# A change to a kernel

A Trainium2 kernel in raw Bass. Each change is traced through the code before it is run; then its result is given, and at the end why.

## The inputs

From the reference program:

~~~python
D_MODEL = 1024
BATCH = 1
SEQ = 128
DEPTH = 2
DEC_BATCH = 1
DEC_SEQ = 128
PAST_LEN = 128
GRID_W = 64
GLA_HEADS = 4
GLA_DK = 64
GLA_DV = 128
GLA_KEY = GLA_HEADS * GLA_DK
GLA_VAL = GLA_HEADS * GLA_DV
GLA_GATE_RANK = 16
GLA_GATE_NORM = 16.0
GLA_CHUNK = 64
CONV_CH = 256
CONV_WIDTH = 31
NA_HEADS = 4
NA_HD = 64
NA_DIM = NA_HEADS * NA_HD
NA_WIN_ROWS = 8
NA_WIN_COLS = 16
NA_QBLOCK = 16
NA_KBLOCK = NA_QBLOCK + NA_WIN_COLS
MIX_WIDTH = GLA_VAL + CONV_CH + NA_DIM
IN_SPLITS = (GLA_KEY, GLA_KEY, GLA_VAL, GLA_VAL, 2 * GLA_GATE_RANK, 2 * CONV_CH, NA_DIM, NA_DIM, NA_DIM)
IN_WIDTH = 2 * GLA_KEY + 2 * GLA_VAL + 2 * GLA_GATE_RANK + 2 * CONV_CH + 3 * NA_DIM
N_EXPERTS = 64
TOP_K = 8
N_GROUPS = 8
TOPK_GROUPS = 4
EXPERT_DIM = 256
SHARED_DIM = 256
ROUTED_SCALE = 2.5
MOE_BLOCK = 128
EPS = 1e-6
kernel_name = 'hybrid_gla_conv_natten_moe_diffusion_step'
~~~

The reference program's inputs, by name, type and shape:

~~~text
x_prompt: float32 [1, 128, 1024]
x_sample: float32 [1, 128, 1024]
state_gla: float32 [1, 2, 2, 4, 64, 128]
cache_na_k: float32 [1, 2, 4, 128, 64]
cache_na_v: float32 [1, 2, 4, 128, 64]
c: float32 [1, 1024]
c_ctx: float32 [1024]
w_ada: float32 [2, 1024, 6144]
b_ada: float32 [2, 6144]
norm_mix: float32 [2, 1024]
norm_ffn: float32 [2, 1024]
w_in: float32 [2, 1024, 2848]
gla_w_gate: float32 [2, 2, 16, 256]
gla_b_gate: float32 [2, 2, 256]
gla_out_norm: float32 [2, 128]
conv_dw: float32 [2, 31, 256]
conv_dw_b: float32 [2, 256]
conv_ln_g: float32 [2, 256]
conv_ln_b: float32 [2, 256]
conv_pw: float32 [2, 256, 256]
na_q_norm: float32 [2, 64]
na_k_norm: float32 [2, 64]
na_rpb: float32 [2, 4, 15, 31]
w_out: float32 [2, 1024, 1024]
router_w: float32 [2, 1024, 64]
router_bias: float32 [2, 64]
exp_w_gate: float32 [2, 64, 1024, 256]
exp_w_up: float32 [2, 64, 1024, 256]
exp_w_down: float32 [2, 64, 256, 1024]
sh_w_gate: float32 [2, 1024, 256]
sh_w_up: float32 [2, 1024, 256]
sh_w_down: float32 [2, 256, 1024]
~~~

## The kernel

This version passes the check below. Parts that the changes do not touch are left out, as marked.

~~~python
import concourse.bass as bass
from concourse import mybir
F32 = mybir.dt.float32
BF16 = mybir.dt.bfloat16
I32 = mybir.dt.int32
U16 = mybir.dt.uint16
ALU = mybir.AluOpType
ACT = mybir.ActivationFunctionType
AX = mybir.AxisListType
P = 128
D = 1024
KT = D // P
DEPTH = 2
STREAMS = 2
# ... lines 15 to 30 left out
EXPERTS = 64
# ... lines 32 to 37 left out
EPS = 1e-6
LEVELS = 7
HALF = P // 2
NEVER = -1e30
RSQRT_SEED = float(0x5F3759DF)
RING = 4
SLOT = 3 * KT * FF
EXPERT_SLOTS = (2, 3, 0, 4, 1)
SLOTS = len(EXPERT_SLOTS)
ADA_CHUNKS = 12
ADA_FIRST = 4
IN_CHUNKS = [(1536, 544), (2080, 768), (0, 512), (512, 512), (1024, 512)]
I_CONV, I_NAX, I_QK, I_V, I_GG = range(5)
OUT_CHUNKS = 2
PRE_SLOTS = 3
ADA_LATER = ADA_CHUNKS - ADA_FIRST
ADA_MADE = [ADA_CHUNKS] * (DEPTH - 1) + [ADA_LATER]
def chunk_list(ada_chunks):
    chunks = [("in", I_CONV), ("in", I_NAX), ("ada", 0), ("in", I_QK), ("ada", 1), ("in", I_V), ("ada", 2), ("in", I_GG)]
    return chunks + [("ada", m) for m in range(3, ada_chunks)] + [("out", half) for half in range(OUT_CHUNKS)] + [("shared", 0)]
CHUNKS = [chunk_list(ada_chunks) for ada_chunks in ADA_MADE]
AT = [{chunk: n for n, chunk in enumerate(chunks)} for chunks in CHUNKS]
PRE = [len(chunks) for chunks in CHUNKS]
ADA_IN = 3
ADA_GLA = 5
I_LR = 0
UNITS_IN = [(I_CONV, 0, 2 * RANK, True, None)] + [(I_CONV, 2 * RANK + P * j, P, True, None) for j in range(4)]
UNITS_IN += [(I_NAX, c0, w, False, st) for st in range(STREAMS) for c0, w in ((0, 512), (512, 256))]
UNITS_IN += [(I_QK, P * j, P, True, None) for j in range(4)]
UNITS_IN += [(I_V, 0, 512, False, st) for st in range(STREAMS)]
UNITS_IN += [(I_GG, 0, 512, False, st) for st in range(STREAMS)]
FIRST_QK = 9
LAST_UNIT = [max(u for u, unit in enumerate(UNITS_IN) if unit[0] == c) for c in range(len(IN_CHUNKS))]
PROJ_BANKS = (6, 7)
MIX_BANKS = (4, 5, 6, 7)
FIRST_BANKS = (2, 3, 6, 7)
# ... lines 74 to 80 stand in the diff
          HALVES, FOUR, HALVES, UNEVEN, HALVES, UNEVEN, FOUR, HALVES, HALVES, UNEVEN, HALVES, FOUR]
PASSES = len(WIDTHS)
WIDE = [sum(ws.count(w) for ws in WIDTHS) for w in range(5)]
def placed():
    at = {w: sum(WIDE[w + 1:]) for w in range(1, 5)}
    experts = []
    for ws in WIDTHS:
        first = 0
        experts.append([])
        for w in ws:
            experts[-1].append((at[w], first, w))
            at[w] += 1
            first += w
    return experts
PLACED = placed()
LOADED = [(p, r) for p, experts in enumerate(PLACED) for r, first, w in experts]
EXPERT_PASS = [p for p, r in LOADED]
assert sorted(r for p, r in LOADED) == list(range(EXPERTS)) and all(sum(ws) == P // TILE for ws in WIDTHS)
LEFT_ROUNDS = 2
R_DW, R_DWB, R_LNG, R_LNB, R_ON, R_QN, R_KN, R_END = 0, 31, 32, 33, 34, 35, 36, 37
LASTING = """left_clear stored const_step x_loaded c_sig c_step y_out c_loaded const_set first_in0 first_in1 first_in2 first_in3
first_done first_kept matrices built x_done act_step dve_step""".split()
PER_LAYER = dict(
    chunk_in0=16 * 7, chunk_in1=16 * 6, chunk_in2=16 * 6, small_in=352, vec_in=128, norm_in=48, attn_in=160,
    shared_in=48, gate_in0=416, gate_in1=384, gate_in2=416, gate_in3=416, gate_in4=416, down_in0=208,
    down_in1=192, down_in2=208, down_in3=208, down_in4=208, ada_done=12, ada_kept=12, bias_in=64,
    square_done=5, mod_shown=2, mod_ready=2, diag_ready=4, hT_shown=8, hT_ready=8, vec_shown=1, vec_ready=1,
    proj_done=17, proj_kept=17, z_shown=2, la_log=2, la_ready=2, conv_sig=2, tap=62, conv_ready=1,
    convT_shown=1, ctok_ready=1, convB_shown=1, conv_neg=2, cact_ready=1, pw_shown=1, cat_conv=1, nq_ready=1,
    kco_ready=1, nT_shown=1, nT_ready=1, bias_ready=1, scores_shown=2, max_ready=2, p_exp=2, p_ready=1,
# ... lines 111 to 117 stand in the diff
    prompt_done=1, scattered=26,)
LEFT = """left_in left_base left_hot left_G left_Xs left_Xk left_gu left_silu left_act left_turned left_kept left_Ys
left_Yk left_done left_over""".split()
def rpb_window(rpb, layer, head, half):
    flat = rpb.rearrange("l h r c -> l (h r c)")
    first = head * RPB_HEAD + (WIN_ROWS - 2 + half) * RPB_COLS + (WIN_COLS - 1) - (GRID_W - 1)
    row = flat[layer, first:first + 1]
    ap = [list(d) for d in row.ap]
    return bass.AP(row.tensor, row.offset, [[1, GRID_W], [RPB_COLS, 2], [1, GRID_W]])
def expert_slot(e):
    return EXPERT_SLOTS[e % SLOTS]
def build(nc, A):
    def sb(name, shape, dt=F32):
        return nc.alloc_sbuf_tensor(name, shape, dt)
    s = {name: nc.alloc_semaphore(name) for name in LASTING + list(PER_LAYER) + LEFT}
    left_numbers = [s[name].num for name in LEFT]
    left_range = range(min(left_numbers), max(left_numbers) + 1)
    assert len(left_range) == len(LEFT)
    current = [0]
    def past(name):
        return PER_LAYER[name] * current[0]
    ring = sb("ring", [P, RING, SLOT])
    x = sb("x", [P, STREAMS, D])
    h = sb("h", [P, STREAMS, D])
    store = sb("store", [P, 5632])
    ada = store[:, 0:1536].rearrange("p (c n) -> p c n", c=ADA_CHUNKS)
    wr = store[:, 1536:2048].rearrange("p (k e) -> p k e", k=KT)
    wpw = store[:, 2048:2560].rearrange("p (c n) -> p c n", c=2)
    diag = store[:, 2560:2816].rearrange("p (s n) -> p s n", s=STREAMS)
    gains = store[0:2 * KT, 2816:2944]
    bias_rows = store[0:4 * ADA_FIRST, 2944:3072]
    hT = store[:, 3584:5632].rearrange("p (k n) -> p k n", k=KT)
    slot4_gate_up = store[:, ADA_FIRST * P:ADA_FIRST * P + 2 * KT * FF]
    work = sb("work", [P, 1536 + 5120])
    nax = work[:, 0:1536].rearrange("p (s n) -> p s n", s=STREAMS)
    mid = work[:, 1536:6656]
# ... lines 154 to 184 left out
    ones = sb("ones", [P, P])
    wanted = sb("wanted", [P, LEFT_ROUNDS * P])
    caps = sb("caps", [P, EXPERTS])
    route = sb("route", [P, 4 * EXPERTS + 1])
    expert_no = sb("expert_no", [P, EXPERTS])
# ... lines 190 to 217 left out
    X = hT[:, :, :].rearrange("p k n -> p (k n)").rearrange("p (b l n) -> p b l n", b=2, n=P)
# ... lines 219 to 227 left out
    hs = mid[:, 2048:5120].bitcast(BF16).rearrange("p (c s k n) -> p c s k n", c=3, s=STREAMS, k=KT)
    X_e = h[:, :, :].rearrange("p s (k n) -> p s k n", k=KT)
    h_by_k = X_e
    hTf = hT[:, :, :].rearrange("p k n -> p (k n)")
# ... lines 232 to 235 left out
    S = tmf[:, 384:640].rearrange("p (s n) -> p s n", s=STREAMS)
# ... lines 237 to 246 left out
    place = route[:, 0:128].rearrange("p (s e) -> p s e", s=2)
    load = naf[0:EXPERTS, 836:900]
# ... lines 249 to 251 left out
    own_load = naf[0:EXPERTS, 1092:1156]
    own_key = naf[0:EXPERTS, 1156:1220]
    keys = naf[0:EXPERTS, 1220:1284]
    order = naf[0:EXPERTS, 1284:1348]
    order_i = route[0:EXPERTS, 192:256].bitcast(mybir.dt.int32)
    load_rank = naf[0:EXPERTS, 1412:1413]
    sel = naf[:, 964:1092].rearrange("p (s e) -> p s e", s=2)
    rank, best = (naf[:, at:at + 16].rearrange("p (s n) -> p s n", s=2) for at in (656, 672))
    tot = naf[:, 688:690]
    ps = nc.alloc_psum_tensor("ps", [P, 8, 512], F32)
    def bank(b, lo=0, hi=512):
        return ps[:, b, lo:hi]
# ... lines 264 to 279 left out
    def ada_product(w, out):
        for kt in range(KT):
            for c in range(4):
                last = nc.tensor.matmul(out[32 * c:32 * (c + 1), :], cs[:, kt, :], w[:, kt, P * c:P * (c + 1)],
                                        start=(kt == 0), stop=(kt == KT - 1))
# ... lines 285 to 294 left out
    CONSTANTS = ((cs, 0.0), (ident, 0.0), (flip, 0.0), (pick, 0.0), (mf_wide, 1.0), (mb_wide, 1.0), (mall, 1.0), (suf, 1.0), (maskf, 1.0),
                 (maskb, 1.0), (maskr, 0.0), (tri8, 1.0), (s0, 0.0), (wg, 0.0), (lrT, 1.0), (hpad, 0.0),
                 (ones, 1.0)) + tuple(
                     (caps[:, sum(WIDE[w + 1:]):sum(WIDE[w:])], float(TILE * w)) for w in range(1, 5) if WIDE[w])
# ... lines 299 to 301 left out
    def pre_slot(n):
        return (n + current[0]) % PRE_SLOTS
    def pre_loaded(eng, n):
        earlier = sum(pre_slot(m) == pre_slot(n) for m in range(n + 1))
        eng.wait_ge(chunk_in[pre_slot(n)], past(f"chunk_in{pre_slot(n)}") + 16 * earlier)
# ... lines 307 to 316 left out
    def gate_up(slot, k):
        return slot_gate_up(slot).rearrange("p (a k n) -> p a k n", a=2, k=KT)[:, :, k, :]
    def down(slot, j, half):
        return slot_down(slot).rearrange("p (j n) -> p j n", j=2)[:, j, 512 * half:512 * (half + 1)]
    def chunk_used(eng, n):
        kind, i = CHUNKS[current[0]][n]
# ... lines 323 to 334 left out
    with nc.Block() as block:
        @block.sync
        def _(sp):
# ... lines 338 to 344 left out
            for layer in range(DEPTH):
                current[0] = layer
# ... lines 347 to 354 left out
                for n in range(PRE[layer]):
                    if n < PRE_SLOTS and layer == 0:
                        sp.wait_ge(s["first_done"], pre_slot(n) + 1)
                    elif n < PRE_SLOTS:
                        experts_done(pre_slot(n))
                        if pre_slot(n) == 0:
# ... lines 361 to 363 left out
                    slot = ring[:, pre_slot(n), :]
                    sem = chunk_in[pre_slot(n)]
                    kind, m = CHUNKS[layer][n]
                    if kind == "ada":
                        dma_in(sp, ada_weights(pre_slot(n)), ada_columns(layer, ADA_FIRST + m) if m < ADA_LATER else
# ... lines 369 to 377 left out
                    else:
                        load_gate_up(sp, pre_slot(n), [A[w][layer] for w in ("sh_w_gate", "sh_w_up")], s["shared_in"],
                                     "(k p) n -> p k n")
                        load_down(sp, pre_slot(n), A["sh_w_down"][layer], s["shared_in"])
# ... lines 382 to 418 left out
                sp.wait_ge(s["order_ready"], past("order_ready") + 1)
                def gate_up_free(k):
# ... lines 421 to 423 left out
                    elif slot in (1, 4):
                        sp.wait_ge(s["sh_gu"], past("sh_gu") + STREAMS)
# ... lines 426 to 429 left out
                    else:
                        chunk_used(sp, max(n for n in range(PRE[layer]) if pre_slot(n) == slot))
# ... lines 432 to 439 left out
                for p in range(PASSES):
                    wave = [k for k in range(EXPERTS) if EXPERT_PASS[k] == p]
                    e = {}
                    for k in wave:
                        r = LOADED[k][1]
                        e[k] = sp.value_load(order_i[0:1, r:r + 1], min_val=0, max_val=EXPERTS - 1)
# ... lines 446 to 457 left out
        def rsqrt_dve(link, ss, v, r0, t, r, scale):
            link(nc.vector.tensor_scalar(v, ss, scale, EPS, ALU.mult, ALU.add))
            link(nc.vector.tensor_scalar(r.bitcast(I32), v.bitcast(I32), -0.5, RSQRT_SEED, ALU.mult, ALU.add))
            nc.vector.tensor_scalar(r0, v, -0.5, None, ALU.mult)
            for _ in range(3):
                link(nc.vector.tensor_tensor(t, r, r, ALU.mult))
                link(nc.vector.tensor_tensor(t, t, r0, ALU.mult))
                link(nc.vector.scalar_tensor_tensor(out=r, in0=t, scalar=1.5, in1=r, op0=ALU.add, op1=ALU.mult))
        def numbers(k, part):
            at, n = ((0, 2), (20, 16), (10, 2), (100, 4), (120, 4), (140, 2))[k]
            return sm[:, at + n * part:at + n * (part + 1)]
# ... lines 469 to 477 left out
        def decayed(eng, tt, g):
# ... lines 479 to 483 left out
            for lv in range(LEVELS):
                w = P >> (lv + 1)
                for part, src in ((0, (k_, q_)[dr]), (1, (q_, k_)[dr])):
                    if lv == 0:
                        views = [X[:, dr, 0, w * part:w * (part + 1)], E[:, dr, part, 0, :], src[:, w * part:w * (part + 1)]]
                    else:
                        views = [t.rearrange("p (h b a r) -> p h b a r", h=2, a=2, r=w)[:, :, :, part, :]
                                 for t in (X[:, dr, lv, :], src)]
                        decay = E[:, dr, :, lv, :].rearrange("p h (b a r) -> p h b a r", a=2, r=w)[:, :, :, part, :]
# ... lines 493 to 501 left out
        def _(pe):
# ... lines 503 to 510 left out
            for layer in range(DEPTH):
                current[0] = layer
# ... lines 513 to 532 left out
                def turn_x(k, st):
                    pe.wait_ge(s["diag_ready"], past("diag_ready") + STREAMS * k + st + 1)
                    for kt in range(KT):
                        last = mm(bank(4 * st + kt // 4, P * (kt % 4), P * (kt % 4 + 1)), x[:, st, P * kt:P * (kt + 1)],
                                  diag[:, st, :], start=True, stop=True)
                        if kt % 4 == 3:
                            last.then_inc(s["hT_shown"], 1)
                def ada_step(m):
                    pre_loaded(pe, AT[current[0]]["ada", m])
# ... lines 542 to 545 left out
                    ada_product(ada_weights(pre_slot(AT[current[0]]["ada", m])), ada_bank(m)).then_inc(s["ada_done"], 1)
# ... lines 547 to 558 left out
                def project(c, units=None):
                    mine = [u for u, unit in enumerate(UNITS_IN) if unit[0] == c]
                    for u in mine if units is None else mine[units]:
                        if u == mine[0]:
                            pre_loaded(pe, AT[current[0]]["in", c])
# ... lines 564 to 567 left out
                        wt = ring[:, pre_slot(AT[current[0]]["in", c]), 0:KT * cw].rearrange("p (k n) -> p k n", k=KT)[:, :, c0:c0 + w]
                        b = PROJ_BANKS[u % len(PROJ_BANKS)]
                        if u == I_LR:
                            for i in range(LR_TILES[0][1]):
                                for j, (k0, k1) in enumerate(LR_TILES):
                                    if k0 + i < k1:
                                        last = mm(ps[w * j:w * (j + 1), b, 0:STREAMS * P], wt[:, k0 + i, :], hT[:, k0 + i, :],
                                                  start=(i == 0), stop=(k0 + i == k1 - 1))
                        for kt in range(0 if u == I_LR else KT):
                            if by_channel:
                                last = mm(ps[0:w, b, 0:STREAMS * P], wt[:, kt, :], hT[:, kt, :],
                                          start=(kt == 0), stop=(kt == KT - 1))
                            else:
                                last = mm(bank(b, 0, w), hT[:, kt, P * st:P * (st + 1)], wt[:, kt, :],
                                          start=(kt == 0), stop=(kt == KT - 1))
# ... lines 583 to 708 left out
                for e in range(2):
                    for a in range(PAIRS):
                        hh, i = 2 * a + e, 2 * e + a
                        c0 = 2 * HEADS * DK + DK * hh
                        out = ps[DK * e:DK * (e + 1), 2, :]
# ... lines 714 to 735 left out
                def mix(half, st, tiles):
                    w = ada_weights(pre_slot(AT[current[0]]["out", half]))
                    for kt in tiles:
                        last = mm(bank(MIX_BANKS[2 * half + st]), cat[:, kt, P * st:P * (st + 1)], w[:, kt, :],
                                  start=(kt == HEADS), stop=(kt == HEADS - 1))
# ... lines 741 to 744 left out
                pre_loaded(pe, AT[current[0]]["out", 0])
# ... lines 746 to 748 left out
                for dr in range(2):
                    for hh in range(HEADS):
                        last = mm(ps[0:DK, dr, DV * hh:DV * (hh + 1)], kd[:, dr, DK * hh:DK * (hh + 1)],
                                  v[:, 0, DV * hh:DV * (hh + 1)], start=True, stop=True)
                last.then_inc(s["st_shown"], 1)
                pre_loaded(pe, AT[current[0]]["out", 1])
                for st in range(STREAMS):
                    mix(1, st, range(HEADS, KT))
                pe.wait_ge(s["st_kept"], past("st_kept") + 1)
                for st in range(STREAMS):
                    pe.wait_ge(s["go_ready"], past("go_ready") + st + 1)
                    for hh in range(HEADS):
                        last = nc.tensor.transpose(bank(st, P * hh, P * (hh + 1)), gg[:, st, P * hh:P * (hh + 1)], ident[:])
                    last.then_inc(s["goT_shown"], 1)
                pe.wait_ge(s["bias_in"], past("bias_in") + 64)
                show_g1(0).then_inc(s["g1_shown"], 1)
                pe.wait_ge(s["cat_gla"], past("cat_gla") + STREAMS)
                show_g1(1).then_inc(s["g1_shown"], 1)
                for half in range(2):
                    mix(half, 0, range(HEADS)).then_inc(s["mix_shown"], 1)
                pe.wait_ge(s["g1_kept"], past("g1_kept") + 2)
                modulation(1, G1_BANKS[0])
                for half in range(2):
                    mix(half, 1, range(HEADS)).then_inc(s["mix_shown"], 1)
                def logits(st):
                    pe.wait_ge(s["hT_ready"], past("hT_ready") + 2 * STREAMS + 2 * (st + 1))
                    for kt in range(KT):
                        last = mm(bank(2 + 4 * st, 0, EXPERTS), hT[:, kt, P * st:P * (st + 1)], wr[:, kt, :],
                                  start=(kt == 0), stop=(kt == KT - 1))
                    last.then_inc(s["logits_shown"], 1)
                def turn_back(st):
                    for kt in range(KT):
                        last = nc.tensor.transpose(bank(H_BANKS[st][kt // 4], P * (kt % 4), P * (kt % 4 + 1)),
                                                   hT[:, kt, P * st:P * (st + 1)], ident[:])
                    last.then_inc(s["h_shown"], 1)
                pe.wait_ge(s["g1_kept"], past("g1_kept") + 4)
                turn_x(1, 0)
                logits(0)
                pe.wait_ge(s["mod_ready"], past("mod_ready") + 2)
                turn_x(1, 1)
# ... lines 789 to 795 stand in the diff
                            at, r = P * (2 * st + half), slice(32 * c, 32 * (c + 1))
# ... lines 797 to 837 stand in the diff
                        for st in range(STREAMS):
                            for part in range(3):
                                last = mm(bank(X_bank, P * k, P * (k + 1)), hs[:, part, st, KT // 2 * half + k, :],
                                          onehot[:, st],
                                          start=(st == 0 and part == 0), stop=(st == STREAMS - 1 and part == 2))
                    return last
                def tiles(p):
                    k0 = EXPERT_PASS.index(p)
                    return [(TILE * (first + i), expert_slot(k0 + c))
                            for c, (r, first, w) in enumerate(PLACED[p]) for i in range(w)]
                def gate_up_pass(b, tiles):
                    for kt in range(KT):
                        for first, slot in tiles:
                            last = mm(ps[first:first + TILE, 4, :], X_e[:, b, kt, first:first + TILE],
                                      gate_up(slot, kt), start=(kt == 0), stop=(kt == KT - 1))
                    return last
                def turn_weights():
                    for st in range(STREAMS):
                        nc.tensor.transpose(bank(5, FF + P * st, FF + P * (st + 1)),
                                            S[:, st], ident[:])
                def turn_acts():
                    a_in = acts[:, 0, :].rearrange("t (p j) -> t j p", j=2)
                    for j in range(2):
                        last = nc.tensor.transpose(bank(5, P * j, P * (j + 1)), a_in[:, j, :], ident[:])
                    return last
                def down_pass(tiles, half):
                    for j in range(2):
                        for first, slot in tiles:
                            last = mm(ps[first:first + TILE, 7, :], turn[:, P * j + first:P * j + first + TILE],
                                      down(slot, j, half), start=(j == 0), stop=(j == 1))
                    return last
                def scatter(streams=range(STREAMS)):
                    for st in streams:
                        for half in range(2):
                            last = mm(bank(2 * st + half), turn[:, FF + P * st:FF + P * (st + 1)],
                                      Y[:, 512 * half:512 * (half + 1)], start=False, stop=False, skip_group_check=True)
                    return last
                pe.wait_ge(s["G_ready"], past("G_ready") + 1)
                pe.wait_ge(s["hs3"], past("hs3") + STREAMS)
# ... lines 877 to 885 left out
                for st in range(STREAMS):
                    pe.wait_ge(s["sh_kept"], past("sh_kept") + st + 1)
                    for half in range(2):
                        for j in range(2):
                            last = mm(bank(2 * st + half), sh_actT[:, st, P * j:P * (j + 1)], down(shared, j, half),
                                      start=(j == 0), stop=False, skip_group_check=True)
                    last.then_inc(s["sh_done"], 1)
                for p in range(PASSES):
# ... lines 894 to 898 left out
                    gate_up_pass(q, tiles(p)).then_inc(s["gu_done"], 1)
# ... lines 900 to 912 left out
                    down_pass(tiles(p), 0).then_inc(s["Y_shown"], 1)
# ... lines 914 to 917 left out
                    down_pass(tiles(p), 1).then_inc(s["Y_shown"], 1)
# ... lines 919 to 956 left out
        def _(act):
# ... lines 958 to 967 left out
            def link(ins):
                count[0] += 1
                ins.then_inc(s["act_step"], 1)
                act.wait_ge(s["act_step"], count[0])
            for layer in range(DEPTH):
                current[0] = layer
                def two(b):
                    return ps[:, b:b + 2, :].rearrange("p b n -> p (b n)")
                def keep_hT(k, st):
                    act.wait_ge(s["hT_shown"], past("hT_shown") + 2 * (STREAMS * k + st) + 1)
                    act.wait_ge(s["mod_ready"], past("mod_ready") + k + 1)
                    for kt in range(KT // 2):
                        last = nc.scalar.activation(hT[:, kt, P * st:P * (st + 1)], bank(4 * st, P * kt, P * (kt + 1)),
                                                    ACT.Identity, scale=mod_scale[:, kt, st:st + 1],
                                                    bias=mod_shift[:, kt, st:st + 1])
# ... lines 983 to 995 left out
                def kept(u):
# ... lines 997 to 1000 left out
                    if u == 0:
                        last = nc.scalar.copy(lrT[0:LR_BIAS, :], ps[0:LR_BIAS, b, 0:STREAMS * P])
                    elif c == I_CONV:
                        last = nc.scalar.copy(ci[:, u - 1, :], wide)
                    elif c == I_QK and u < FIRST_QK + 2:
                        last = nc.scalar.mul(qT[:, u - FIRST_QK, :], wide, float(DK) ** -0.5)
# ... lines 1007 to 1013 left out
                def kept_all(c):
                    for u, unit in enumerate(UNITS_IN):
                        if unit[0] == c:
                            kept(u)
                for u in range(4):
                    kept(u)
# ... lines 1020 to 1022 left out
                kept(4)
# ... lines 1024 to 1062 left out
                kept(LAST_UNIT[I_GG] - 1)
                act.wait_ge(s["pw_shown"], past("pw_shown") + 1)
                nc.scalar.copy(cat[:, 4:6, :], bank(4).rearrange("p (o n) -> p o n", o=2)).then_inc(s["cat_conv"], 1)
                kept(LAST_UNIT[I_GG])
                act.wait_ge(s["pT_shown"], past("pT_shown") + 1)
                nc.scalar.copy(pT, ps[:, 1:4, :].rearrange("p b (i n) -> p (b i) n", n=P)).then_inc(s["pT_ready"], 1)
                keep_ada(3)
                for g in range(8):
# ... lines 1071 to 1076 left out
                    nc.scalar.activation(E[:, g % 2, :, 0:levels, :],
                                         ps[:, 0:2, 0:HALF * levels].rearrange("p b (l n) -> p b l n", n=HALF), ACT.Exp)\
# ... lines 1079 to 1095 left out
                nc.scalar.copy(hflat[0:DK, 0:1024], ps[0:DK, 0:2, :].rearrange("p b n -> p (b n)")).then_inc(s["st_kept"], 1)
# ... lines 1097 to 1101 left out
                for u in range(4):
# ... lines 1103 to 1105 left out
                    nc.scalar.copy(g1[u].rearrange("p (b n) -> p b n", b=2),
                                   ps[:, first:first + 2, 256 * half:256 * (half + 1)]).then_inc(s["g1_kept"], 1)
# ... lines 1108 to 1119 left out
                def score(st):
                    act.wait_ge(s["logits_shown"], past("logits_shown") + st + 1)
                    nc.scalar.activation(scores[:, st, :], bank(2 + 4 * st, 0, EXPERTS), ACT.Sigmoid)\
                      .then_inc(s["scored"], 1)
                def copy_h(st):
                    act.wait_ge(s["h_shown"], past("h_shown") + st + 1)
                    for half in range(2):
                        last = nc.scalar.copy(h_by_k[:, st, :, 64 * half:64 * (half + 1)],
                                              bank(H_BANKS[st][half]).rearrange("t (n k) -> t k n", k=KT))
                    last.then_inc(s["h_copied"], 1)
                def split_h(part, st):
                    return nc.scalar.copy(hs[:, part, st], h_by_k[:, st])
# ... lines 1132 to 1134 left out
                act.wait_ge(s["h_copied"], past("h_copied") + 1)
                split_h(0, 0).then_inc(s["hs1"], 1)
                copy_h(1)
                act.wait_ge(s["h_copied"], past("h_copied") + 2)
                split_h(0, 1).then_inc(s["hs1"], 1)
                for st in range(STREAMS):
                    act.wait_ge(s["rest1"], past("rest1") + st + 1)
                    split_h(1, st).then_inc(s["hs2"], 1)
                act.wait_ge(s["g2_shown"], past("g2_shown") + 1)
# ... lines 1144 to 1146 left out
                last.then_inc(s["g2_kept"], 1)
                act.wait_ge(s["tables_shown"], past("tables_shown") + 1)
                nc.scalar.copy(tables, ps[0:EXPERTS, 6, :].rearrange("p (a n) -> p a n", a=4)).then_inc(s["tables_kept"], 1)
                for st in range(STREAMS):
                    act.wait_ge(s["rest2"], past("rest2") + st + 1)
                    split_h(2, st).then_inc(s["hs3"], 1)
                for st in range(STREAMS):
                    act.wait_ge(s["sh_gu"], past("sh_gu") + st + 1)
# ... lines 1155 to 1180 left out
                with act.If(left_any > 0):
                    with act.Fori(0, EXPERTS) as k:
                        tokens = act.value_load(left_i[0:1, bass.ds(k, 1)], min_val=0, max_val=STREAMS * P)
                        for r in range(LEFT_ROUNDS):
                            m = k * LEFT_ROUNDS + r + 1
                            with act.If(tokens > P * r):
                                act.wait_ge(s["left_done"], m)
                                if r == 0:
                                    e = act.value_load(order_i[0:1, bass.ds(k, 1)], min_val=0, max_val=EXPERTS - 1)
# ... lines 1190 to 1208 left out
        def _(dve):
# ... lines 1210 to 1216 left out
            def link(ins):
                count[0] += 1
                ins.then_inc(s["dve_step"], 1)
                dve.wait_ge(s["dve_step"], count[0])
            for layer in range(DEPTH):
                current[0] = layer
                tt, ts, stt = nc.vector.tensor_tensor, nc.vector.tensor_scalar, nc.vector.scalar_tensor_tensor
                def two(b):
                    return ps[:, b:b + 2, :].rearrange("p b n -> p (b n)")
                tmflat = tm[:].rearrange("p l n -> p (l n)")
                def scale_shift(k, b):
# ... lines 1228 to 1231 left out
                    stt(out=mod_scale, in0=shown[:, 0], scalar=1.0,
                        in1=gain[:, KT * k:KT * (k + 1)].unsqueeze(2).broadcast_to([P, KT, STREAMS]), op0=ALU.add, op1=ALU.mult)
                    nc.vector.tensor_copy(mod_shift, shown[:, 1]).then_inc(s["mod_ready"], 1)
                def diagonal(st, r):
                    ts(diag[:, st, :], ident[:], r, None, ALU.mult).then_inc(s["diag_ready"], 1)
                def keep_hT(k, st):
                    dve.wait_ge(s["hT_shown"], past("hT_shown") + 2 * (STREAMS * k + st) + 2)
                    dve.wait_ge(s["mod_ready"], past("mod_ready") + k + 1)
                    for kt in range(KT // 2, KT):
                        at = P * (kt - KT // 2)
                        last = ts(hT[:, kt, P * st:P * (st + 1)], bank(4 * st + 1, at, at + P), mod_scale[:, kt, st:st + 1],
                                  mod_shift[:, kt, st:st + 1], ALU.mult, ALU.add)
# ... lines 1244 to 1249 left out
                link(nc.vector.tensor_reduce(numbers(N_IN, 0)[:, 1:2], hTf[:, D:2 * D], AX.X, ALU.add))
# ... lines 1251 to 1257 left out
                for st in range(STREAMS):
                    dve.wait_ge(s["la_log"], past("la_log") + st + 1)
                    z = la[:, st, :, :].rearrange("p a n -> p (a n)")
                    link(stt(out=z, in0=bank(st), scalar=0.0, in1=z, op0=ALU.min, op1=ALU.subtract))
                    ts(z, z, 1.0 / 16.0, None, ALU.mult).then_inc(s["la_ready"], 1)
# ... lines 1263 to 1267 left out
                for t in range(TAPS):
                    for c in range(2):
# ... lines 1270 to 1272 left out
                        if t == 0:
                            ins = ts(cacc[:, c, :, :], shifted, wt, vecT[:, c, R_DWB:R_DWB + 1], ALU.mult, ALU.add)
                        else:
                            dve.wait_ge(s["tap"], past("tap") + k - 1)
                            ins = stt(out=cacc[:, c, :, :], in0=shifted, scalar=wt, in1=cacc[:, c, :, :],
                                      op0=ALU.mult, op1=ALU.add)
# ... lines 1279 to 1283 left out
                link(nc.vector.tensor_reduce(numbers(N_QK, 0), sq.rearrange("p s (g d) -> p (s g) d", d=DK), AX.X, ALU.add))
                rsqrt_dve(link, *[numbers(N_QK, j) for j in range(5)], 1.0 / DK)
                r = numbers(N_QK, 4)
                link(ts(r.rearrange("p (s g) -> p s g", s=2)[:, :, 0:HEADS], r.rearrange("p (s g) -> p s g", s=2)[:, :, 0:HEADS],
                        float(DK) ** -0.5, None, ALU.mult))
# ... lines 1289 to 1295 left out
                link(nc.vector.tensor_reduce(conv_mean, tok, AX.X, ALU.add))
                link(ts(conv_mean, conv_mean, -1.0 / CONV_CH, None, ALU.mult))
                for st in range(STREAMS):
                    link(ts(cTok[:, st, :], tok[:, st, :], conv_mean[:, st:st + 1], None, ALU.add))
                link(tt(cSq, cTok, cTok, ALU.mult))
                link(nc.vector.tensor_reduce(numbers(N_CONV, 0), cSq, AX.X, ALU.add))
                rsqrt_dve(link, *[numbers(N_CONV, j) for j in range(5)], 1.0 / CONV_CH)
                for st in range(STREAMS):
                    last = ts(cTok[:, st, :], cTok[:, st, :], numbers(N_CONV, 4)[:, st:st + 1], None, ALU.mult)
# ... lines 1305 to 1308 left out
                for st in range(STREAMS):
                    dve.wait_ge(s["scores_shown"], past("scores_shown") + st + 1)
                    sc = (ps[:, 0:2, 0:256], ps[:, 2:4, :])[st].rearrange("p e (a k) -> p e a k", a=2)
                    link(nc.vector.tensor_reduce(mx[:, 4 * st:4 * st + 4].rearrange("p (e a) -> p e a", e=2), sc, AX.X,
                                                 ALU.max))
                    ts(mx[:, 4 * st:4 * st + 4], mx[:, 4 * st:4 * st + 4], -1.0, None, ALU.mult).then_inc(s["max_ready"], 1)
# ... lines 1315 to 1318 left out
                def combine(g):
# ... lines 1320 to 1323 left out
                    def shown(lv):
                        at = P * (lv % 4)
                        return ps[:, 4 + lv // 4:8:2, at:at + P]
# ... lines 1327 to 1347 left out
                for st in range(STREAMS):
# ... lines 1349 to 1359 left out
                    link(nc.vector.tensor_reduce(numbers(N_GLA + st, 0), t4, AX.X, ALU.add))
# ... lines 1361 to 1364 left out
                def mixed(st, half):
# ... lines 1366 to 1370 left out
                    tt(xs, xs, g1[u], ALU.add).then_inc(s["x_mid"], 1)
                def inverse_root(st):
                    dve.wait_ge(s["square_done"], past("square_done") + 1 + 2 * (st + 1))
                    n = [numbers(N_FFN, j)[:, st:st + 1] for j in range(5)]
                    link(tt(n[0], half_ss[:, 2 * st:2 * st + 1], half_ss[:, 2 * st + 1:2 * st + 2], ALU.add))
# ... lines 1376 to 1382 left out
                    mixed(1, half)
                keep_hT(1, 0)
                inverse_root(1)
                keep_hT(1, 1)
                dve.wait_ge(s["scored"], past("scored") + STREAMS)
                for st in range(STREAMS):
                    last = tt(biased[:, st, :], scores[:, st, :], rbias[:], ALU.add)
                link(last)
                for st in range(STREAMS):
                    for g in range(GROUPS):
                        last = nc.vector.max(top[:, st, g, :], biased[:, st, PER_GROUP * g:PER_GROUP * (g + 1)])
                link(last)
                link(tt(grp, top[:, :, :, 0], top[:, :, :, 1], ALU.add))
                other = grp.unsqueeze(2).broadcast_to([P, STREAMS, GROUPS, GROUPS])
                own = grp.unsqueeze(3).broadcast_to([P, STREAMS, GROUPS, GROUPS])
                earlier = tri8[:].unsqueeze(1).broadcast_to([P, STREAMS, GROUPS, GROUPS])
                link(tt(ties, other, own, ALU.is_equal))
                tt(beats, other, own, ALU.is_gt)
                link(tt(ties, ties, earlier, ALU.mult))
                link(tt(beats, beats, ties, ALU.add))
                link(nc.vector.tensor_reduce(rank, beats, AX.X, ALU.add))
                link(ts(rank, rank, TOP_GROUPS - 0.5, NEVER, ALU.is_gt, ALU.mult))
                bs = biased.rearrange("p s (g n) -> p s g n", n=PER_GROUP)
                link(tt(bs, bs, rank.unsqueeze(3).broadcast_to([P, STREAMS, GROUPS, PER_GROUP]), ALU.add))
                for st in range(STREAMS):
                    last = nc.vector.max(best[:, st, :], biased[:, st, :])
                link(last)
                for st in range(STREAMS):
                    last = nc.vector.match_replace(out=chosen[:, st, :], in_to_replace=best[:, st, :],
                                                   in_values=biased[:, st, :], imm_value=3 * NEVER)
                link(last)
                link(ts(sel, chosen, 2 * NEVER, None, ALU.is_lt))
                nc.vector.memset(sm[:, 177:178], 0.0).then_inc(s["chosen_ready"], 1)
                link(tt(chosen, sel, scores, ALU.mult))
                link(nc.vector.tensor_reduce(tot, chosen, AX.X, ALU.add))
                link(nc.vector.reciprocal(tot, tot))
# ... lines 1419 to 1456 stand in the diff
                        if out and out[-1][0] + out[-1][3] == r and out[-1][2] == w:
                            out[-1][3] += 1
                        else:
                            out.append([r, first, w, 1])
                    return [(r, TILE * first, TILE * w, n) for r, first, w, n in out]
                def spread(t, r, cap, n):
                    return t[:, :, r:r + n].unsqueeze(3).broadcast_to([P, STREAMS, n, cap])
                def onehot(out, p):
                    for r, first, cap, n in runs(p):
                        last = tt(out[:, :, first:first + n * cap].rearrange("p s (n c) -> p s n c", n=n),
                                  wanted[:, 0:cap].unsqueeze(1).unsqueeze(1).broadcast_to([P, STREAMS, n, cap]),
                                  spread(place, r, cap, n), ALU.is_equal)
                    return last
                def weigh(hot, p):
                    for r, first, cap, n in runs(p):
                        last = tt(S[:, :, first:first + n * cap].rearrange("p s (n c) -> p s n c", n=n),
                                  hot[:, :, first:first + n * cap].rearrange("p s (n c) -> p s n c", n=n),
                                  spread(gate, r, cap, n), ALU.mult)
                    return last
                dve.wait_ge(s["places"], past("places") + 1)
                onehot(G[0], 0).then_inc(s["G_ready"], 1)
                onehot(G[1], 1).then_inc(s["G_ready"], 1)
                dve.wait_ge(s["G_ready"], past("G_ready") + 1)
                weigh(G[0], 0).then_inc(s["S_ready"], 1)
                for st in range(STREAMS):
                    dve.wait_ge(s["sh_silu"], past("sh_silu") + st + 1)
                    tt(acts[:, st, :], silu[:, st, :], bank(4 + st, FF, 2 * FF), ALU.mult).then_inc(s["sh_act"], 1)
                dve.wait_ge(s["sh_turned"], past("sh_turned") + STREAMS)
                for p in range(PASSES):
                    dve.wait_ge(s["silu_done"], past("silu_done") + p + 1)
                    tt(acts[:, 0, :], silu[:, 0, :], bank(4, FF, 2 * FF), ALU.mult).then_inc(s["act_done"], 1)
                    dve.wait_ge(s["Y_shown"], past("Y_shown") + 2 * p + 1)
                    nc.vector.tensor_copy(Y[:, 0:512], bank(7)).then_inc(s["Y_kept"], 1)
                    if p + 1 < PASSES:
                        dve.wait_ge(s["G_ready"], past("G_ready") + p + 2)
# ... lines 1492 to 1500 left out
                with dve.If(left_any > 0):
                    tt(place, place, caps[:].unsqueeze(1).broadcast_to([P, STREAMS, EXPERTS]), ALU.subtract)\
                      .then_inc(s["left_base"], 1)
                    dve.wait_ge(s["left_base"], 1)
                    with dve.Fori(0, EXPERTS) as k:
                        tokens = dve.value_load(left_i[0:1, bass.ds(k, 1)], min_val=0, max_val=STREAMS * P)
                        for r in range(LEFT_ROUNDS):
                            m = k * LEFT_ROUNDS + r + 1
                            with dve.If(tokens > P * r):
                                dve.wait_ge(s["left_done"], m)
                                tt(G[0], wanted[:, P * r:P * (r + 1)].unsqueeze(1).broadcast_to([P, STREAMS, P]),
                                   place[:, :, bass.ds(k, 1)].broadcast_to([P, STREAMS, P]), ALU.is_equal)\
# ... lines 1513 to 1528 left out
                for st in range(STREAMS):
# ... lines 1530 to 1534 left out
                    tt(x[:, st, :], x[:, st, :], tmflat, ALU.add).then_inc(s["x_done"], 1)
                    dve.wait_ge(s["x_done"], STREAMS * layer + st + 1)
        @block.gpsimd
        def _(pool):
            number(wanted[:], [[1, LEFT_ROUNDS * P]])
            number(expert_no[:], [[0, EXPERTS]], mult=1)
# ... lines 1541 to 1567 left out
            for layer in range(DEPTH):
                current[0] = layer
                if layer == 0:
# ... lines 1571 to 1597 left out
                    for whole, halved in ((mf_wide, mf), (mb_wide, mb)):
                        step(nc.gpsimd.tensor_tensor(halved[:], whole[:, :, 0:HALF], whole[:, :, HALF:P], ALU.add))
# ... lines 1600 to 1602 left out
                nc.gpsimd.tensor_tensor(biasr, biasr, maskr[:].unsqueeze(1).broadcast_to([P, HEADS, P]), ALU.add)\
# ... lines 1604 to 1647 left out
~~~

## The check

Each version is built for the chip and then run in the instruction-level simulator with its race detector on. The run must end, and the outputs must be finite and agree with the reference within bounds. A version can fail by a data race, a semaphore race, a deadlock, NaN or inf, wrong values, a read of memory that it has not written, or a refusal by the build. The simulator fills memory that was never written with NaN and refuses most reads of bytes that still belong to an earlier tile.

## Change 1, to the kernel above

~~~diff
--- before.py
+++ after.py
@@ -74,7 +74,7 @@
 STORES = 4
 G2_BANKS = (0, 1, 3, 7)
 G1_BANKS = (2, 3, 0, 1)
-H_BANKS = ((3, 7), (4, 5))
+H_BANKS = ((3, 7), (0, 1))
 TILE = 32
 HALVES, UNEVEN, FOUR = (2, 2), (3, 1), (1, 1, 1, 1)
 WIDTHS = [HALVES, FOUR, (4,), UNEVEN, (2, 1, 1), HALVES, FOUR, UNEVEN, HALVES, HALVES, UNEVEN, FOUR, HALVES, UNEVEN,
@@ -111,7 +111,7 @@
     pT_shown=1, pT_ready=1, pv_shown=1, cat_na=1, decay_shown=8, E_ready=8, X_ready=8, pair_shown=16,
     masked=8, o_shown=8, go_ready=2, goT_shown=2, g1_shown=2, g1_kept=4, h_shown=2, h_copied=2,
     cat_gla=2, st_pre=1, st_exp=1, kd_ready=1, st_shown=1, st_kept=1, mix_shown=4, x_mid=4, logits_shown=2,
-    scored=2, g2_shown=1, g2_kept=1, hs1=2, hs2=2, hs3=2, ordered=1, tables_shown=1, tables_kept=1,
+    scored=2, g2_shown=1, g2_kept=1, hs1=2, hs2=2, hs3=2, ordered=1, placed=1, order_kept=1, tables_shown=1, tables_kept=1,
     order_shown=1, sorted_shown=1, order_ready=1, rest1=2, rest2=2, chosen_ready=1, counted=1, places=1,
     sh_gu=2, sh_silu=2, sh_act=2, sh_turned=2, sh_kept=2, sh_done=2, G_ready=26, S_ready=26, X_shown=52,
     X_kept=52, gu_done=26, silu_done=26, act_done=26, turned=26, turn_kept=26, Y_shown=52, Y_kept=52,
@@ -789,7 +789,15 @@
                 turn_back(0)
                 logits(1)
                 turn_back(1)
-                pe.wait_ge(s["h_copied"], past("h_copied") + 1)
+                shared = pre_slot(AT[current[0]]["shared", 0])
+                def shared_gate_up(st, tiles):
+                    for kt in tiles:
+                        last = mm(bank(4 + st), hT[:, kt, P * st:P * (st + 1)], gate_up(shared, kt),
+                                  start=(kt == 0), stop=(kt == KT - 1))
+                    return last
+                pe.wait_ge(s["shared_in"], past("shared_in") + 48)
+                shared_gate_up(0, range(0, 4))
+                pe.wait_ge(s["h_copied"], past("h_copied") + STREAMS)
                 for st in range(STREAMS):
                     for half in range(2):
                         for c in range(4):
@@ -797,41 +805,35 @@
                             last = mm(bank(G2_BANKS[c], at, at + P), pick[r, c, st, :], ada[r, 10 + half, :],
                                       start=True, stop=True)
                 last.then_inc(s["g2_shown"], 1)
-                shared = pre_slot(AT[current[0]]["shared", 0])
-                def shared_gate_up(st, tiles):
-                    for kt in tiles:
-                        last = mm(bank(4 + st), hT[:, kt, P * st:P * (st + 1)], gate_up(shared, kt),
-                                  start=(kt == 0), stop=(kt == KT - 1))
-                    return last
                 pe.wait_ge(s["chosen_ready"], past("chosen_ready") + 1)
                 pe.wait_ge(s["scored"], past("scored") + STREAMS)
+                mm(bank(2, 128, 128 + EXPERTS), ones[:], sel[:, 0, :], start=True, stop=False)
+                mm(bank(2, 128, 128 + EXPERTS), ones[:], sel[:, 1, :], start=False, stop=True)
+                for st in range(STREAMS):
+                    last = mm(ps[0:EXPERTS, 2, 192:192 + EXPERTS], sel[:, st, :], ones[:, 0:EXPERTS], start=(st == 0),
+                              stop=(st == STREAMS - 1))
                 mm(bank(2, 0, EXPERTS), suf[:, 1, :], sel[:, 0, :], start=True, stop=True)
                 mm(bank(2, 64, 64 + EXPERTS), suf[:, 1, :], sel[:, 1, :], start=True, stop=False)
-                mm(bank(2, 64, 64 + EXPERTS), ones[:], sel[:, 0, :], start=False, stop=True)
-                mm(bank(2, 128, 128 + EXPERTS), ones[:], sel[:, 0, :], start=True, stop=False)
-                mm(bank(2, 128, 128 + EXPERTS), ones[:], sel[:, 1, :], start=False, stop=True)
-                for st in range(STREAMS):
-                    last = mm(ps[0:EXPERTS, 2, 192:192 + EXPERTS], sel[:, st, :], ones[:, 0:EXPERTS], start=(st == 0),
-                              stop=(st == STREAMS - 1))
-                last.then_inc(s["counted"], 1)
-                pe.wait_ge(s["shared_in"], past("shared_in") + 48)
-                pe.wait_ge(s["h_copied"], past("h_copied") + STREAMS)
-                shared_gate_up(0, range(0, 3))
+                mm(bank(2, 64, 64 + EXPERTS), ones[:], sel[:, 0, :], start=False, stop=True).then_inc(s["counted"], 1)
+                shared_gate_up(0, range(4, 6))
                 pe.wait_ge(s["ordered"], past("ordered") + 1)
+                mm(ps[0:EXPERTS, 5, 0:EXPERTS], expert_no[0:EXPERTS, :], order, start=True, stop=True)
+                mm(ps[0:EXPERTS, 5, EXPERTS:2 * EXPERTS], own_load, order, start=True, stop=True)\
+                    .then_inc(s["order_shown"], 1)
+                shared_gate_up(0, range(6, 7))
+                pe.wait_ge(s["placed"], past("placed") + 1)
                 for st2 in range(STREAMS):
                     nc.tensor.transpose(ps[0:EXPERTS, 6, P * st2:P * (st2 + 1)], place[:, st2, :], ident[:])
                     last = nc.tensor.transpose(ps[0:EXPERTS, 6, P * (2 + st2):P * (3 + st2)],
                                                gate[:, st2, :], ident[:])
                 last.then_inc(s["tables_shown"], 1)
-                mm(ps[0:EXPERTS, 2, 256:256 + EXPERTS], expert_no[0:EXPERTS, :], order, start=True, stop=True)
-                mm(ps[0:EXPERTS, 2, 320:320 + EXPERTS], own_load, order, start=True, stop=True)\
-                    .then_inc(s["order_shown"], 1)
+                shared_gate_up(0, range(7, KT)).then_inc(s["sh_gu"], 1)
                 pe.wait_ge(s["tables_kept"], past("tables_kept") + 1)
                 pe.wait_ge(s["g2_kept"], past("g2_kept") + 1)
                 for a in range(4):
                     last = mm(bank(7, EXPERTS * a, EXPERTS * (a + 1)), tables[:, a, :], order, start=True, stop=True)
                 last.then_inc(s["sorted_shown"], 1)
-                shared_gate_up(0, range(3, KT)).then_inc(s["sh_gu"], 1)
+                pe.wait_ge(s["order_kept"], past("order_kept") + 1)
                 shared_gate_up(1, range(KT)).then_inc(s["sh_gu"], 1)
                 def gather(X_bank, onehot, half):
                     for k in range(KT // 2):
@@ -1419,38 +1421,42 @@
                 for st in range(STREAMS):
                     last = ts(gate[:, st, :], chosen[:, st, :], tot[:, st:st + 1], ROUTED_SCALE, ALU.mult, ALU.mult)
                 link(last)
-                def rest(part, kept, left):
-                    for st in range(STREAMS):
-                        dve.wait_ge(s[kept], past(kept) + st + 1)
-                        tt(h_by_k[:, st], h_by_k[:, st], hs[:, part, st], ALU.subtract).then_inc(s[left], 1)
-                rest(0, "hs1", "rest1")
+                def rest(part, kept, left, st):
+                    dve.wait_ge(s[kept], past(kept) + st + 1)
+                    tt(h_by_k[:, st], h_by_k[:, st], hs[:, part, st], ALU.subtract).then_inc(s[left], 1)
+                rest(0, "hs1", "rest1", 0)
                 dve.wait_ge(s["counted"], past("counted") + 1)
-                for st in range(STREAMS):
-                    link(stt(out=place[:, st, 0:EXPERTS], in0=bank(2, 64 * st, 64 * (st + 1)), scalar=1.0,
-                             in1=sel[:, st, :], op0=ALU.add, op1=ALU.mult))
-                    link(ts(place[:, st, 0:EXPERTS], place[:, st, 0:EXPERTS], -1.0, None, ALU.add))
                 link(nc.vector.tensor_copy(own_load, ps[0:EXPERTS, 2, 192:192 + EXPERTS]))
                 link(stt(out=own_key, in0=own_load, scalar=-float(EXPERTS), in1=expert_no[0:EXPERTS, :], op0=ALU.mult,
                          op1=ALU.add))
-                link(ts(keys, ps[0:EXPERTS, 2, 128:128 + EXPERTS], -float(EXPERTS), None, ALU.mult))
-                link(tt(keys, keys, wanted[0:EXPERTS, 0:EXPERTS], ALU.add))
+                link(stt(out=keys, in0=ps[0:EXPERTS, 2, 128:128 + EXPERTS], scalar=-float(EXPERTS),
+                         in1=wanted[0:EXPERTS, 0:EXPERTS], op0=ALU.mult, op1=ALU.add))
                 link(tt(keys, own_key, keys, ALU.is_gt))
                 link(nc.vector.tensor_reduce(load_rank, keys, AX.X, ALU.add))
                 ts(order, wanted[0:EXPERTS, 0:EXPERTS], load_rank, None, ALU.is_equal).then_inc(s["ordered"], 1)
-                dve.wait_ge(s["rest1"], past("rest1") + STREAMS)
-                rest(1, "hs2", "rest2")
+                for st in range(STREAMS):
+                    last = stt(out=place[:, st, 0:EXPERTS], in0=bank(2, 64 * st, 64 * (st + 1)), scalar=1.0,
+                               in1=sel[:, st, :], op0=ALU.add, op1=ALU.mult)
+                link(last)
+                ts(place[:], place[:], -1.0, None, ALU.add).then_inc(s["placed"], 1)
                 dve.wait_ge(s["order_shown"], past("order_shown") + 1)
-                nc.vector.tensor_copy(order_i, ps[0:EXPERTS, 2, 256:256 + EXPERTS]).then_inc(s["order_ready"], 1)
-                link(nc.vector.tensor_copy(load, ps[0:EXPERTS, 2, 320:320 + EXPERTS]))
+                nc.vector.tensor_copy(order_i, ps[0:EXPERTS, 5, 0:EXPERTS]).then_inc(s["order_ready"], 1)
+                nc.vector.tensor_copy(load, ps[0:EXPERTS, 5, EXPERTS:2 * EXPERTS]).then_inc(s["order_kept"], 1)
+                rest(0, "hs1", "rest1", 1)
+                dve.wait_ge(s["order_kept"], past("order_kept") + 1)
                 link(tt(load, load, caps[0:EXPERTS, :], ALU.subtract))
                 link(ts(load, load, 0.0, None, ALU.max))
                 nc.vector.tensor_copy(left_i, load)
                 link(nc.vector.tensor_reduce(any_left, load, AX.X, ALU.max))
                 nc.vector.tensor_copy(any_left_i, any_left)
+                dve.wait_ge(s["rest1"], past("rest1") + 1)
+                rest(1, "hs2", "rest2", 0)
                 dve.wait_ge(s["sorted_shown"], past("sorted_shown") + 1)
                 nc.vector.tensor_copy(place, bank(7, 0, 128).rearrange("p (s e) -> p s e", s=STREAMS))
                 nc.vector.tensor_copy(gate[:], bank(7, 128, 256).rearrange("p (s e) -> p s e", s=STREAMS))\
                   .then_inc(s["places"], 1)
+                dve.wait_ge(s["rest1"], past("rest1") + STREAMS)
+                rest(1, "hs2", "rest2", 1)
                 def runs(p):
                     out = []
                     for r, first, w in PLACED[p]:
~~~

### Trace

**Step 1. Inventory of the diff.**
- `H_BANKS[1]` goes from (4, 5) to (0, 1). It affects `turn_back(1)` on TensorE and `copy_h(1)` on ScalarE.
- `PER_LAYER` gains `placed=1, order_kept=1`.
- PE: the `shared_gate_up` definition and the `shared_in` wait move up. Tiles 0..3 of stream 0 go to bank 4 before g2. The `h_copied` wait becomes +2.
- PE: the counting products in bank 2 are reordered, with `counted` on the last. The order products move to bank 5, columns 0:128. The table transposes wait on `placed`. Tiles split 4/2/1/1. A wait on `order_kept` precedes stream 1.
- DVE: `rest` takes one stream. `keys` is fused. `place` is made after `order`. `order_i` and `load` come from bank 5. The four `rest` calls are spread out.

**Step 2. Banks 0 and 1 for `turn_back(1)`.** Who used them last? `turn_x(1, 0)` writes `bank(4 * st + kt // 4)`, which is 0 and 1. ScalarE reads bank 0 and DVE reads bank 1 in `keep_hT(1, 0)`. `logits(0)` waits for `hT_ready` at 2*2+2 = 6, so the stream 0 keeps are in, and `logits(1)` waits for 8 before `turn_back(1)` issues. The next writers are the g2 products in `G2_BANKS` (0, 1, 3, 7), and these now wait for `h_copied` at +2, after both of ScalarE's copies. The old +1 would have been short here; the new line covers it.

**Step 3. Bank 4 written early.** `turn_x(1, 1)` filled banks 4 and 5, and `logits(1)`'s wait for 8 shows both read. No `H_BANKS` entry names bank 4 any more. The weights need `shared_in` +48, and that wait stands directly before tile 0. Can waiting earlier deadlock? The shared chunk is n=19 in layer 0, slot 19%3=1, and n=15 in layer 1, slot 16%3=1. Its predecessor in the slot is n=16 or n=12, an ada chunk, before the two out chunks PE has already consumed. The body of `chunk_used` is left out, so its exact semaphore is not seen; by position in the list nothing later than this wait is indicated.

**Step 4. Open accumulation in bank 4.** Tile 0 has start; tiles 1..3, 4..5, 6 and 7 have none. In between, starts occur in banks 0, 1, 3, 7, then 2, 5, 6. The Trainium skill's PSUM page limits a first matmul's clearing to its own 2 KiB bank, so bank 4 keeps its bits. The tiles 0-3, 4-5, 6, 7 cover all eight once.

**Step 5. Counting groups in bank 2.** Order: columns 128:192 start, then accumulate; 192:256 on partitions 0:64 start, then accumulate; 0:64 alone; 64:128 start, then the `ones` product accumulates. Does any start cut an open group? Each pair finishes before the next start, so none does. Data already finished is not cleared. `counted` sits on the last product, and matmuls complete in order. `scored` +2 precedes these, so ScalarE's read of `logits(0)` in bank 2 is over.

**Step 6. DVE arithmetic.** `keys` = bank 2 columns 128:192 * -64 + `wanted`, the same value as the two old instructions, with one PSUM input. `own_key` is linked before `is_gt`. `place`: two `stt` into disjoint streams, a link on the second, then one `ts` over both. Is the first `stt` covered? VectorE's queue is strict FIFO and the link waits for the later one's completion, so it is. The result (count+1)*sel-1 is unchanged. `place[:]` indexes an AP with fewer indices than dims, as `h_by_k[:, st]` does.

**Step 7. `placed` and the bank 2 reads.** The `stt` reads of bank 2 happen after `ordered`. Does PE write bank 2 meanwhile? After `counted` it writes bank 4, then 5, 4, and 6 after `placed`. Nothing goes to bank 2 until the `sh_done` products, which are beyond `placed`. The transposes read `place` after `placed` and `gate`, which was linked long before. Bank 6 held `logits(1)`, read before `scored` reached 2.

**Step 8. Bank 5.** It is free by `hT_ready` 8. The order products need `order`, covered by `ordered`, and `own_load`, linked before it. Both are start/stop groups in disjoint columns. DVE waits for `order_shown`, then copies `order_i` (`order_ready`) and `load` (`order_kept`). PE's `shared_gate_up(1)` overwrites bank 5 only after `order_kept` +1, which in FIFO order also implies the first copy. `load` is next used after DVE's own `order_kept` wait, so the read-after-write is fenced. The `any_left_i` copy still precedes the `places` increment.

**Step 9. Does the split of `rest` close a cycle?** ScalarE: hs1=1, `copy_h(1)`, hs1=2, wait rest1≥1, hs2=1, wait rest1≥2, hs2=2, g2, tables, then rest2. DVE:
- `rest(0, 0)` needs hs1≥1 and gives rest1=1.
- It then waits `counted`, which needs PE past `h_copied` 2, `chosen_ready` and `scored`, none behind rest1.
- `ordered`, `placed`, then `order_shown`, which PE gives on `ordered` alone.
- `rest(0, 1)` gives rest1=2, releasing ScalarE to hs2=2, g2_kept and tables_kept.
- `rest(1, 0)` needs hs2≥1, already reachable.
- `sorted_shown` needs tables_kept and g2_kept, both now reachable.
- `rest(1, 1)` needs hs2≥2 and gives rest2=2.

PE's `order_kept` wait is met by a DVE instruction before `sorted_shown`. No cycle.

**Step 10. Data order on `h_by_k` and `hs`.** `rest(1, 0)` rewrites stream 0 after rest1≥1 (its own earlier write) and hs2≥1 (ScalarE's read finished). `rest(1, 1)` has rest1≥2 and hs2≥2. ScalarE's rest1≥1 wait may be issued with both increments outstanding; is that a semaphore race? Both come from the in-order DVE, so the first always supplies value 1. The gather waits hs3 +2, behind both rest2 values. Layer 1 adds `past("rest1")` = 2 and so on; `placed` and `order_kept` are incremented once a layer, matching 1.

**Step 11. Remaining consumers.** `sh_gu` first fires earlier, on tile 7 of stream 0; ScalarE waits per stream and bank 4 is complete by then. SyncE's refill of slots 1 and 4 needs `sh_gu` 2, still the last shared product, after every PE read of `hT` and g2's read of `ada`. Semaphores total roughly 155, and `LEFT` stays contiguous. Aliases of `tables` and `scores` are left out; no write of theirs moves ahead of an ordering it had, on the printed lines.

**Step 12. Weighing.** No fault was met. The riskiest new access is PE's stream 1 product in bank 5 over the order results, closed by `pe.wait_ge(s["order_kept"], past("order_kept") + 1)`. Next is g2 in banks 0 and 1, closed by the `h_copied` wait for `STREAMS`. The remaining doubt lies in the unprinted lines. The forecast is that this version passes.

Verdict before the run: it passes the check (chance of passing: 88 in 100).

### Result

The version passed the check. It also gave the right result on a Trainium2 chip.

## Why change 1 passed

A near version failed with a data race:

~~~text
PsumBankConflict: PSUM bank conflict (core 0): PE WRITE(ps) and the earlier DVE READ(ps) both use PSUM bank 2, partitions 0-31, and nothing orders them: the earlier instruction is DVE instruction #365 and engine PE is only synchronized with DVE instructions through #363.
Prior Instruction I-13339 : DVE TensorScalarPtr out=[dt.float32@route_set+64:[[257, 128], [1, 64]]] in=[dt.float32@ps_set+1088:[[4096, 128], [1, 64]], 1, dt.float32@work_set+1028:[[6656, 128], [1, 64]]] op0=AluOpType.add reverse0=False op1=AluOpType.mult reverse1=False apply_transpose=False is_tensor_scalar_addr=False is_scalar_tensor_tensor=True is_tensor_tensor_scan=False negate_second_output=False  update:S[dve_step]++1
[cut]
~~~

From that version to this one:

~~~diff
--- before.py
+++ after.py
@@ -112,5 +112,5 @@
     masked=8, o_shown=8, go_ready=2, goT_shown=2, g1_shown=2, g1_kept=4, h_shown=2, h_copied=2,
     cat_gla=2, st_pre=1, st_exp=1, kd_ready=1, st_shown=1, st_kept=1, mix_shown=4, x_mid=4, logits_shown=2,
-    scored=2, g2_shown=1, g2_kept=1, hs1=2, hs2=2, hs3=2, ordered=1, placed=1, tables_shown=1, tables_kept=1,
+    scored=2, g2_shown=1, g2_kept=1, hs1=2, hs2=2, hs3=2, ordered=1, placed=1, order_kept=1, tables_shown=1, tables_kept=1,
     order_shown=1, sorted_shown=1, order_ready=1, rest1=2, rest2=2, chosen_ready=1, counted=1, places=1,
     sh_gu=2, sh_silu=2, sh_act=2, sh_turned=2, sh_kept=2, sh_done=2, G_ready=26, S_ready=26, X_shown=52,
@@ -818,6 +818,6 @@
                 shared_gate_up(0, range(4, 6))
                 pe.wait_ge(s["ordered"], past("ordered") + 1)
-                mm(ps[0:EXPERTS, 2, 256:256 + EXPERTS], expert_no[0:EXPERTS, :], order, start=True, stop=True)
-                mm(ps[0:EXPERTS, 2, 320:320 + EXPERTS], own_load, order, start=True, stop=True)\
+                mm(ps[0:EXPERTS, 5, 0:EXPERTS], expert_no[0:EXPERTS, :], order, start=True, stop=True)
+                mm(ps[0:EXPERTS, 5, EXPERTS:2 * EXPERTS], own_load, order, start=True, stop=True)\
                     .then_inc(s["order_shown"], 1)
                 shared_gate_up(0, range(6, 7))
@@ -834,4 +834,5 @@
                     last = mm(bank(7, EXPERTS * a, EXPERTS * (a + 1)), tables[:, a, :], order, start=True, stop=True)
                 last.then_inc(s["sorted_shown"], 1)
+                pe.wait_ge(s["order_kept"], past("order_kept") + 1)
                 shared_gate_up(1, range(KT)).then_inc(s["sh_gu"], 1)
                 def gather(X_bank, onehot, half):
@@ -1440,7 +1441,8 @@
                 ts(place[:], place[:], -1.0, None, ALU.add).then_inc(s["placed"], 1)
                 dve.wait_ge(s["order_shown"], past("order_shown") + 1)
-                nc.vector.tensor_copy(order_i, ps[0:EXPERTS, 2, 256:256 + EXPERTS]).then_inc(s["order_ready"], 1)
-                link(nc.vector.tensor_copy(load, ps[0:EXPERTS, 2, 320:320 + EXPERTS]))
+                nc.vector.tensor_copy(order_i, ps[0:EXPERTS, 5, 0:EXPERTS]).then_inc(s["order_ready"], 1)
+                nc.vector.tensor_copy(load, ps[0:EXPERTS, 5, EXPERTS:2 * EXPERTS]).then_inc(s["order_kept"], 1)
                 rest(0, "hs1", "rest1", 1)
+                dve.wait_ge(s["order_kept"], past("order_kept") + 1)
                 link(tt(load, load, caps[0:EXPERTS, :], ALU.subtract))
                 link(ts(load, load, 0.0, None, ALU.max))
~~~

The weak place is the order products. Change 1 moves the `ordered` increment ahead of the `place` instructions on the Vector engine, so after `ordered` that engine still reads `bank(2, 64 * st, 64 * (st + 1))`. TensorE waits only on `ordered` before the order products. They are safe because they write `ps[0:EXPERTS, 5, 0:EXPERTS]` and the next 64 columns, in bank 5.

The near version wrote them at `ps[0:EXPERTS, 2, 256:256 + EXPERTS]`. In its message, DVE #365 reads `ps_set+1088`, which is bank 2, column 64, and writes `route_set+64`: the `place` instruction for stream 1. TensorE was ordered only through #363, likely the one that increments `ordered`. The PE write is likely the first order product. The columns are disjoint, yet the message and the PSUM page both decide by bank and partitions.

In the kernel before the change, both `place` streams came before `ordered`, so the same bank 2 write was safe. Bank 5 is needed again for `shared_gate_up(1, range(KT))`. There `pe.wait_ge(s["order_kept"], past("order_kept") + 1)` holds TensorE until both copies out are done. No run shows that wait removed.

The trace in hindsight. The forecast was right. Step 7 decided it: it saw the `place` reads fall after `ordered` and listed TensorE's writes up to `placed` as banks 4, 5, 4, with 6 after it, none in bank 2. Step 8 closed the reuse of bank 5. Recounted: `hT_ready` thresholds 6 and 8, shared chunks 19 and 15 in slot 1, 151 semaphores against "roughly 155". Step 12 called the stream 1 write in bank 5 riskiest; the near run failed on the bank 2 reads of step 7 instead. Step 3 rested on the unprinted body of `chunk_used`, step 7's claim about later bank 2 writes on unprinted lines before the `sh_done` products, step 11 on unprinted aliases. The simulator pass settles these for the simulator, and the correct chip result supports them there.

To carry over. When a semaphore increment is moved ahead of PSUM reads on the same engine, list every PSUM read and write the waiter then issues and check it by bank and partitions, not by columns. If the output moves to another bank, check that the bank's next writer waits for the copies out.
